# Layer 1 index scores and value projection: ReLU results and value products staged in SBUF rings, with the value low parts moved to the GpSimd engine

A Trainium2 kernel in raw Bass, reviewed for correctness before it was run.

## The reference

~~~python
import math
import jax, jax.numpy as jnp
from jax import lax
import numpy as np
D_MODEL = 1024
BATCH = 1
SEQ = 1024
DEPTH = 2
CHUNK = 64
Q_BLOCK = 128
F32 = jnp.float32
HEAD_DIM = 64
N_HEADS_SB = 8
N_HEADS_FOX = 8
FORGET_BIAS = 3.0
N_HEADS_DSA = 16
DSA_LATENT = 192
DSA_ROPE = 64
DSA_KEY_DIM = DSA_ROPE + DSA_LATENT
DSA_V_HEAD = 64
IDX_HEADS = 16
IDX_DIM = 64
IDX_TOPK = 256
IDX_SCALE = (IDX_HEADS * IDX_DIM) ** -0.5
ROPE_THETA = 500000.0
D_FF = 2816
CONV_WIDTH = 3
LN_EPS = 1e-5
ALPHA = (2 * DEPTH) ** 0.25
BETA = (8 * DEPTH) ** -0.25
W_IN_AB = 3 * (N_HEADS_SB + N_HEADS_FOX) * HEAD_DIM + N_HEADS_FOX
W_IN_C = N_HEADS_DSA * DSA_KEY_DIM + DSA_ROPE + DSA_LATENT + IDX_HEADS * IDX_DIM + IDX_DIM + IDX_HEADS
kernel_name = 'hybrid_stickbreak_fox_dsa_convffn'
def layer_norm(x, g, b):
    xf = x.astype(F32)
    mu = xf.mean(-1, keepdims=True)
    var = jnp.square(xf - mu).mean(-1, keepdims=True)
    y = (xf - mu) * lax.rsqrt(var + LN_EPS)
    return (y * g.astype(F32) + b.astype(F32)).astype(x.dtype)
def partial_rope(x, positions):
    d = x.shape[-1]
    rot = d // 4
    half = rot // 2
    freqs = ROPE_THETA ** (-jnp.arange(half, dtype=F32) / half)
    ang = positions.astype(F32)[..., None] * freqs
    ang = ang.reshape(ang.shape[:2] + (1,) * (x.ndim - 3) + (half,))
    cos, sin = jnp.cos(ang), jnp.sin(ang)
    xf = x.astype(F32)
    x1, x2, rest = xf[..., :half], xf[..., half:rot], xf[..., rot:]
    out = jnp.concatenate([x1 * cos - x2 * sin, x2 * cos + x1 * sin, rest], axis=-1)
    return out.astype(x.dtype)
def to_blocks(a):
    b, s = a.shape[:2]
    return a.reshape((b, s // Q_BLOCK, Q_BLOCK) + a.shape[2:]).swapaxes(0, 1)
def from_blocks(a):
    nb, b = a.shape[:2]
    return a.swapaxes(0, 1).reshape((b, nb * Q_BLOCK) + a.shape[3:])
def stick_breaking_attention(q, k, v):
    s_len, dh = q.shape[1], q.shape[3]
    scale = dh ** -0.5
    kf, vf = k.astype(F32), v.astype(F32)
    key_pos = jnp.arange(s_len)
    def block(args):
        i, qb = args
        qpos = i * Q_BLOCK + jnp.arange(Q_BLOCK)
        mask = key_pos[None, :] < qpos[:, None]
        z = jnp.einsum('bqhd,bshd->bhqs', qb.astype(F32), kf) * scale
        log_stay = jnp.where(mask, jax.nn.log_sigmoid(-z), 0.0)
        after = lax.cumsum(log_stay, axis=3, reverse=True) - log_stay
        w = jnp.where(mask, jnp.exp(jax.nn.log_sigmoid(z) + after), 0.0)
        return jnp.einsum('bhqs,bshd->bqhd', w, vf)
    out = lax.map(block, (jnp.arange(s_len // Q_BLOCK), to_blocks(q)))
    return from_blocks(out).astype(q.dtype)
def forgetting_attention(q, k, v, f_logit):
    s_len, dh = q.shape[1], q.shape[3]
    scale = dh ** -0.5
    kf, vf = k.astype(F32), v.astype(F32)
    cum = jnp.cumsum(jax.nn.log_sigmoid(f_logit.astype(F32)), axis=1)
    cum_k = cum.transpose(0, 2, 1)
    key_pos = jnp.arange(s_len)
    def block(args):
        i, qb, cq = args
        qpos = i * Q_BLOCK + jnp.arange(Q_BLOCK)
        mask = key_pos[None, :] <= qpos[:, None]
        logits = (jnp.einsum('bqhd,bshd->bhqs', qb.astype(F32), kf) * scale
                  + cq.transpose(0, 2, 1)[..., None] - cum_k[:, :, None, :])
        p = jax.nn.softmax(jnp.where(mask, logits, -jnp.inf), axis=-1)
        return jnp.einsum('bhqs,bshd->bqhd', p, vf)
    out = lax.map(block, (jnp.arange(s_len // Q_BLOCK), to_blocks(q), to_blocks(cum)))
    return from_blocks(out).astype(q.dtype)
def dsa_attention(q, k_lat, q_idx, k_idx, w_idx):
    s_len = q.shape[1]
    topk = min(IDX_TOPK, s_len // 4)
    scale = DSA_KEY_DIM ** -0.5
    klf, kif = k_lat.astype(F32), k_idx.astype(F32)
    key_pos = jnp.arange(s_len)
    def block(args):
        i, qb, qib, wb = args
        qpos = i * Q_BLOCK + jnp.arange(Q_BLOCK)
        visible = key_pos[None, :] < (qpos[:, None] // CHUNK + 1) * CHUNK
        idx_logits = jax.nn.relu(jnp.einsum('bqhd,bsd->bqhs', qib.astype(F32), kif))
        score = jnp.einsum('bqh,bqhs->bqs', wb.astype(F32), idx_logits) * IDX_SCALE
        score = jnp.where(visible[None], score, -jnp.inf)
        top_val, top_idx = lax.top_k(score, topk)
        valid = jnp.isfinite(top_val)
        k_sel = jax.vmap(lambda kb, ib: kb[ib])(klf, top_idx)
        logits = jnp.einsum('bqhd,bqkd->bqhk', qb.astype(F32), k_sel) * scale
        p = jax.nn.softmax(jnp.where(valid[:, :, None, :], logits, -jnp.inf), axis=-1)
        return jnp.einsum('bqhk,bqkc->bqhc', p, k_sel[..., DSA_ROPE:])
    out = lax.map(block, (jnp.arange(s_len // Q_BLOCK), to_blocks(q), to_blocks(q_idx), to_blocks(w_idx)))
    return from_blocks(out).astype(q.dtype)
def mixer_sb_fox(x, w_in, b_f, w_o):
    b, s, _ = x.shape
    gw = N_HEADS_SB * HEAD_DIM
    h = x @ w_in
    parts = jnp.split(h, [gw, 2 * gw, 3 * gw, 4 * gw, 5 * gw, 6 * gw], axis=-1)
    qa, ka, va = [p.reshape(b, s, N_HEADS_SB, HEAD_DIM) for p in parts[:3]]
    qb, kb, vb = [p.reshape(b, s, N_HEADS_FOX, HEAD_DIM) for p in parts[3:6]]
    f_logit = parts[6] + b_f
    oa = stick_breaking_attention(qa, ka, va).reshape(b, s, -1)
    ob = forgetting_attention(qb, kb, vb, f_logit).reshape(b, s, -1)
    return jnp.concatenate([oa, ob], axis=-1) @ w_o
def mixer_dsa(x, positions, w_in, w_uv, w_o):
    b, s, _ = x.shape
    h = x @ w_in
    c0 = N_HEADS_DSA * DSA_KEY_DIM
    c1 = c0 + DSA_ROPE
    c2 = c1 + DSA_LATENT
    c3 = c2 + IDX_HEADS * IDX_DIM
    c4 = c3 + IDX_DIM
    q, k_r, c_lat, q_idx, k_idx, w_idx = jnp.split(h, [c0, c1, c2, c3, c4], axis=-1)
    q = partial_rope(q.reshape(b, s, N_HEADS_DSA, DSA_KEY_DIM), positions)
    k_lat = partial_rope(jnp.concatenate([k_r, c_lat], axis=-1), positions)
    q_idx = partial_rope(q_idx.reshape(b, s, IDX_HEADS, IDX_DIM), positions)
    k_idx = partial_rope(k_idx, positions)
    ctx = dsa_attention(q, k_lat, q_idx, k_idx, w_idx)
    o = jnp.einsum('bshc,hcd->bshd', ctx, w_uv).reshape(b, s, -1)
    return o @ w_o
def conv_ffn(x, w_up, conv_w, conv_b, w_down):
    s = x.shape[1]
    gate, up = jnp.split(x @ w_up, 2, axis=-1)
    gp = jnp.pad(gate, ((0, 0), (CONV_WIDTH - 1, 0), (0, 0)))
    conv = conv_b + conv_w[0] * gp[:, 0:s]
    for j in range(1, CONV_WIDTH):
        conv = conv + conv_w[j] * gp[:, j:j + s]
    return (jax.nn.gelu(conv) * up) @ w_down
def setup_inputs(seed: int = 0) -> dict:
    key = jax.random.key(seed)
    ks = jax.random.split(key, 32)
    nrm = lambda k, shape, scale: jax.random.normal(k, shape, F32) * scale
    offsets = jax.random.randint(ks[1], (BATCH, 1), 0, 4096, dtype=jnp.int32)
    positions = (offsets + jnp.arange(SEQ, dtype=jnp.int32)[None, :]).astype(jnp.int32)
    inp = {'x': nrm(ks[0], (BATCH, SEQ, D_MODEL), 1.0), 'positions': positions}
    d_in = D_MODEL ** -0.5
    inp['l0_w_in'] = nrm(ks[2], (D_MODEL, W_IN_AB), d_in)
    inp['l0_b_f'] = FORGET_BIAS + nrm(ks[3], (N_HEADS_FOX,), 0.1)
    inp['l0_w_o'] = nrm(ks[4], (D_MODEL, D_MODEL), d_in * BETA)
    inp['l0_ln1_g'] = 1.0 + nrm(ks[5], (D_MODEL,), 0.02)
    inp['l0_ln1_b'] = nrm(ks[6], (D_MODEL,), 0.02)
    inp['l0_w_up'] = nrm(ks[7], (D_MODEL, 2 * D_FF), d_in)
    inp['l0_conv_w'] = nrm(ks[8], (CONV_WIDTH, D_FF), CONV_WIDTH ** -0.5)
    inp['l0_conv_b'] = nrm(ks[9], (D_FF,), 0.02)
    inp['l0_w_down'] = nrm(ks[10], (D_FF, D_MODEL), D_FF ** -0.5 * BETA)
    inp['l0_ln2_g'] = 1.0 + nrm(ks[11], (D_MODEL,), 0.02)
    inp['l0_ln2_b'] = nrm(ks[12], (D_MODEL,), 0.02)
    inp['l1_w_in'] = nrm(ks[13], (D_MODEL, W_IN_C), d_in)
    inp['l1_w_uv'] = nrm(ks[14], (N_HEADS_DSA, DSA_LATENT, DSA_V_HEAD), DSA_LATENT ** -0.5)
    inp['l1_w_o'] = nrm(ks[15], (N_HEADS_DSA * DSA_V_HEAD, D_MODEL), (N_HEADS_DSA * DSA_V_HEAD) ** -0.5 * BETA)
    inp['l1_ln1_g'] = 1.0 + nrm(ks[16], (D_MODEL,), 0.02)
    inp['l1_ln1_b'] = nrm(ks[17], (D_MODEL,), 0.02)
    inp['l1_w_up'] = nrm(ks[18], (D_MODEL, 2 * D_FF), d_in)
    inp['l1_conv_w'] = nrm(ks[19], (CONV_WIDTH, D_FF), CONV_WIDTH ** -0.5)
    inp['l1_conv_b'] = nrm(ks[20], (D_FF,), 0.02)
    inp['l1_w_down'] = nrm(ks[21], (D_FF, D_MODEL), D_FF ** -0.5 * BETA)
    inp['l1_ln2_g'] = 1.0 + nrm(ks[22], (D_MODEL,), 0.02)
    inp['l1_ln2_b'] = nrm(ks[23], (D_MODEL,), 0.02)
    return inp
def reference(x, positions,
              l0_w_in, l0_b_f, l0_w_o, l0_ln1_g, l0_ln1_b,
              l0_w_up, l0_conv_w, l0_conv_b, l0_w_down, l0_ln2_g, l0_ln2_b,
              l1_w_in, l1_w_uv, l1_w_o, l1_ln1_g, l1_ln1_b,
              l1_w_up, l1_conv_w, l1_conv_b, l1_w_down, l1_ln2_g, l1_ln2_b):
    mixer_params = [(l0_w_in, l0_b_f, l0_w_o), (l1_w_in, l1_w_uv, l1_w_o)]
    norm1 = [(l0_ln1_g, l0_ln1_b), (l1_ln1_g, l1_ln1_b)]
    ffn_params = [(l0_w_up, l0_conv_w, l0_conv_b, l0_w_down), (l1_w_up, l1_conv_w, l1_conv_b, l1_w_down)]
    norm2 = [(l0_ln2_g, l0_ln2_b), (l1_ln2_g, l1_ln2_b)]
    for i in range(DEPTH):
        if i % 2 == 0:
            m = mixer_sb_fox(x, *mixer_params[i])
        else:
            m = mixer_dsa(x, positions, *mixer_params[i])
        x = layer_norm(ALPHA * x + m, *norm1[i])
        x = layer_norm(ALPHA * x + conv_ffn(x, *ffn_params[i]), *norm2[i])
    return x
_drawn_inputs = setup_inputs
def setup_inputs(seed=0):
    import zlib
    import numpy as np
    out = dict(_drawn_inputs(seed))
    spreads = {}
    factors = {'l0_b_f': 64.0,
     'l0_conv_b': 8.0,
     'l0_ln2_g': 2.688,
     'l1_ln1_g': 2.785,
     'l1_ln1_b': 2.782,
     'l1_conv_b': 8.0,
     'l1_ln2_g': 7.971,
     'l1_ln2_b': 8.211}
    for name, (base, spread) in spreads.items():
        noise = np.random.default_rng([zlib.crc32(name.encode()), seed]).standard_normal(out[name].shape)
        drawn = base * np.exp(spread * noise) if base else spread * noise
        out[name] = __import__('jax').numpy.asarray(drawn.astype(out[name].dtype))
    for name, factor in factors.items():
        out[name] = (out[name] * factor).astype(out[name].dtype)
    return out
~~~

## The kernel before

This version passed the check below.

Parts that the change does not touch are left out, as marked.

~~~python
import numpy as np
from contextlib import ExitStack
import concourse.bass as bass
from concourse import mybir
F32 = mybir.dt.float32
BF16 = mybir.dt.bfloat16
I32 = mybir.dt.int32
ALU = mybir.AluOpType
ACT = mybir.ActivationFunctionType
AX = mybir.AxisListType
P = 128
D_MODEL = 1024
SEQ = 1024
DEPTH = 2
KT = D_MODEL // P
TB = SEQ // P
HALF = SEQ // 2
CHUNK = 64
HEAD_DIM = 64
N_SB = 8
N_FOX = 8
N_PAIRS = (N_SB + N_FOX) // 2
N_DSA = 16
LATENT = 192
ROPE = 64
KEY_DIM = ROPE + LATENT
IDX_HEADS = 16
IDX_DIM = 64
TOPK = min(256, SEQ // 4)
IDX_SCALE = float(IDX_HEADS * IDX_DIM) ** -0.5
SB_SCALE = float(HEAD_DIM) ** -0.5
DSA_SCALE = float(KEY_DIM) ** -0.5
THETA = 500000.0
D_FF = 2816
FT = D_FF // P
ALPHA = float((2 * DEPTH) ** 0.25)
LN_EPS = 1e-5
MASKED = -1e30
HIDDEN_SCORE = -1e38
TAKEN_SCORE = -3e38
SLOTS = 4
LATE_BLOCKS = list(range(TB // 2, TB))
EARLY_BLOCKS = list(range(TB // 2))
BLOCKS = LATE_BLOCKS + EARLY_BLOCKS
GROUP = TB // 2
STEPS = 16
TURN_LAG = {"sb": 3, "fox": 3}
# ... lines 48 to 52 left out
BATCHES = batches_through(STEPS - 1)
# ... lines 54 to 93 left out
def program(nc, t_in, out):
    with ExitStack() as ctx:
        start = (nc.sbuf_base + 63) // 64 * 64
        KB = 1024
# ... lines 98 to 109 left out
        def sem(name):
            return nc.alloc_semaphore(name)
# ... lines 112 to 136 left out
        ps = ctx.enter_context(nc.psum_tensor("ps", [P, 8, 512], F32))
        def banks(b):
            return ps[:, b:b + 2, :].rearrange("p a n -> p (a n)")
        w_loaded = [sem(f"w_loaded{s}") for s in range(SLOTS)]
# ... lines 141 to 279 left out
        tables = nc.dram_tensor("rope_tables", (4, P, SEQ), F32, kind="Internal").ap()
        cum_dram = nc.dram_tensor("cum_rows", (N_FOX, 3, SEQ), BF16, kind="Internal").ap()
# ... lines 282 to 288 left out
        CONST_STEPS, GATE_STEPS, QK_COPIES = 9, 10, 6
# ... lines 290 to 300 left out
        def start_scalar(act):
# ... lines 302 to 310 left out
            act.wait_ge(s_wf, 32)
            act.activation(gate_x[:, :], banks(0)[0:8, :], ACT.Identity, bias=gate_b[:, 0:1]).then_inc(s_gact, 1)
            act.wait_ge(s_gact, 1)
            act.activation(gate_a[:, :], gate_x[:, :], ACT.Abs).then_inc(s_gact, 1)
# ... lines 315 to 465 left out
        def proj_evac_lo(dve, e, pair):
            hi, lo, src = proj_dst(e, pair)
            dve.wait_ge(s_pjh, 6 * pair + e + 1)
            dve.tensor_tensor(lo, src, hi, ALU.subtract).then_inc(s_pjl, 1)
        def make_current_qk(act, hh, pair):
            wait_if(act, s_qk, STEPS * (pair - 1) + 8 * (hh + 1))
# ... lines 472 to 499 left out
        class Turning:
# ... lines 501 to 507 left out
            def turn(self, pe, pair, t, weights, ready):
                pe.wait_ge(weights, ready)
                for n, j0, m in batch_list(t):
                    wait_if(pe, self.lo, BATCHES * pair + n - 1)
                    for j in range(m):
                        dst, cols = ps[:, 5 + n % 2, j * P:(j + 1) * P], slice((j0 + j) * P, (j0 + j + 1) * P)
# ... lines 514 to 526 left out
            def write_lo(self, dve, pair, t):
                for n, j0, m in batch_list(t):
                    hi, lo, src = self.views(t, n, j0, m)
                    dve.wait_ge(self.hi, BATCHES * pair + n + 1)
                    dve.tensor_tensor(lo, src, hi, ALU.subtract).then_inc(self.lo, 1)
            def prob_free(self, pair, t):
                p, last = before(pair, t, 4)
# ... lines 534 to 542 left out
        def pair_tensor(pe, pair, kind, prev, project):
            for slot in slots_of(kind, prev, 5):
# ... lines 545 to 567 left out
                for part, cuts in enumerate((((0, 3), (0, 1)), ((3, TB), (1, TB // 2)))):
# ... lines 569 to 575 left out
                    if part == 0:
                        pe.wait_ge(turning.lo, BATCHES * p + batches_through(4 * group + 3))
                        wait_if(pe, s_ol, 4 * p + group)
                    for j in range(*cuts[g]):
# ... lines 580 to 659 left out
        def pair_vector(dve, pair, kind, prev, project):
            own = pair - N_SB // 2
            for slot in slots_of(kind, prev, 5):
# ... lines 663 to 682 left out
                if found:
                    p, group = found
                    hi, lo, rows, _ = mix_views(group, p)
                    dve.wait_ge(s_oh, 4 * p + group + 1)
                    dve.tensor_tensor(lo, ps[rows, 7, :], hi, ALU.subtract).then_inc(s_ol, 1)
                kind1, p1, t1 = trailing(pair, slot, kind, prev, 1)
                n1 = (query_block(t1) + 1) * P
# ... lines 690 to 834 left out
        PLAIN = 2
        SUMMED = FT - 2 * PLAIN
# ... lines 837 to 844 left out
        def back_and_norm(tag, feed, tiles, act_hi, act_lo, names, free_at, bank_of, next_feed, early, load_x=None,
# ... lines 846 to 977 left out
            def scalar_program(act):
                def deviation(i):
                    cell = ln_rstd[:, BLOCKS[i]:BLOCKS[i] + 1]
                    act.wait_ge(s_ve, TB * at + i + 1)
                    act.activation(cell, cell, ACT.Sqrt).then_inc(s_sd, 1)
                def highs(i):
                    act.wait_ge(s_nt, TB * at + i + 1)
# ... lines 985 to 1010 left out
            def vector_program(dve):
                def accumulate(i):
                    g, j, b = i // GROUP, i % GROUP, BLOCKS[i]
                    block_done(dve, g, j)
                    if load_x is not None:
                        dve.wait_ge(s_x[g], 16 * GROUP)
                    dve.scalar_tensor_tensor(x_res[:, b, :], x_res[:, b, :], ALPHA, banks(bank_of[j]), ALU.mult,
                                             ALU.add).then_inc(s_acc, 1)
                    dve.wait_ge(s_acc, TB * at + i + 1)
                    for h in range(2):
                        dve.bn_stats(ln_stats[:, b, 6 * h:6 * h + 6],
                                     x_res[:, b, h * HALF:(h + 1) * HALF]).then_inc(s_st, 1)
                    dve.wait_ge(s_st, 2 * TB * at + 2 * i + 2)
                    dve.bn_aggr(ln_mv[:, b, :], ln_stats[:, b, :]).then_inc(s_mv, 1)
# ... lines 1025 to 1038 left out
                def lows(i):
                    for h, (hi, lo, src) in enumerate(turned_views(i)):
                        dve.wait_ge(s_nh, 2 * TB * at + 2 * i + h + 1)
                        if spill is not None:
                            dve.wait_ge(s_nf, 2 * TB * layer + 2 * i + h + 1)
                        dve.tensor_tensor(lo, src, hi, ALU.subtract).then_inc(s_nl, 1)
                if rotary:
                    rotary_vector(dve)
# ... lines 1047 to 1079 left out
        side = Room(res_at)
        sums_hi, sums_lo = [[side(f"token_sum_{n}{q}", [P, 4, HALF], BF16) for q in range(3)] for n in ("hi", "lo")]
        mixed_hi, mixed_lo, last_hi, last_lo = [[None, None] for _ in range(4)]
        for a in range(2):
            last_hi[a], last_lo[a] = [side(f"up_operand_{n}{a}", [P, HALF], BF16) for n in ("hi", "lo")]
        mixed_hi[0], mixed_lo[0] = [side(f"mixed_{n}0", [P, SEQ], BF16) for n in ("hi", "lo")]
        assert side.at <= res_at + 32 * KB
        x_spilled = [nc.dram_tensor(f"x_spilled{n}", (P, TB, D_MODEL), F32, kind="Internal").ap() for n in range(2)]
        room = Room(after_hid)
        conv = [room(f"conv{a}", [P, SEQ], F32) for a in range(2)]
        first_product = [room(f"first_product{a}", [P, HALF], F32) for a in range(2)]
        shared, early_part = [room(n, [P, HALF], F32) for n in ("shared_part", "early_part")]
        mixed_hi[1], mixed_lo[1] = [room(f"mixed_{n}1", [P, SEQ], BF16) for n in ("hi", "lo")]
        conv_w = [sb(f"conv_w_up{n}", [P, FT * 4], F32, 2560) for n in range(2)]
        assert keep.at <= 2560
# ... lines 1095 to 1102 left out
        def feed_forward_up(layer, feed, conv_rows, next_feed):
            gate_late, gate_early, up_early, up_late = 1, 0, 2, 3
            late, early = slice(HALF, SEQ), slice(0, HALF)
            lower, upper = slice(0, 4), slice(4, KT)
            pairs0 = FT * layer
# ... lines 1108 to 1116 left out
            def gpsimd_program(pool):
# ... lines 1118 to 1130 left out
                for m in range(2 * PLAIN, FT):
                    a, i = place(m)
                    j = steps0 + m - 2 * PLAIN
                    lead, trail = 2 * a, 2 * a + 1
                    x, y = w_stage[lead][:, 0:HALF], w_stage[lead][:, HALF:SEQ]
                    z, w = w_stage[trail][:, 0:HALF], w_stage[trail][:, HALF:SEQ]
                    pool.wait_ge(w_loaded[lead], 16 * (feed.use(lead, i) + 1))
                    pool.wait_ge(s_wh, 2 * j + 1)
# ... lines 1139 to 1159 left out
            def tensor_program(pe):
# ... lines 1161 to 1174 left out
                for m in range(2 * PLAIN, FT):
                    a, i = place(m)
                    j = steps0 + m - 2 * PLAIN
                    lead, trail, base = 2 * a, 2 * a + 1, 4 * a
                    left, right = slice(0, HALF), slice(HALF, SEQ)
                    pe.wait_ge(s_wlo, 2 * j + 1)
                    pe.wait_ge(s_hm, pairs0 + m - 1)
# ... lines 1182 to 1207 left out
            def scalar_program(act):
# ... lines 1209 to 1223 left out
                def plain_operands(m):
# ... lines 1225 to 1231 left out
                    if m >= 2 * PLAIN + 2:
                        act.wait_ge(s_pu, 5 * (j - 2) + 4)
                    act.activation(last_hi[a][:, :], w_stage[trail][:, HALF:SEQ], ACT.Copy).then_inc(s_wh, 1)
                def mixed_operands(m):
                    a, i = place(m)
# ... lines 1237 to 1279 left out
            def vector_program(dve):
# ... lines 1281 to 1283 left out
                def taps(m):
                    a, i = place(m)
                    gate = banks(4 * a)
                    def tap(q):
                        return conv_w[layer][:, 4 * m + q:4 * m + q + 1]
# ... lines 1289 to 1299 left out
                def gated(m):
# ... lines 1301 to 1304 left out
                    else:
                        dve.wait_ge(s_cb, 7 * (steps0 + m - 2 * PLAIN) + 6)
                    dve.tensor_tensor(conv[a][:, :], conv[a][:, :], banks(4 * a + 2), ALU.mult).then_inc(s_hm, 1)
                def hidden_lo(m):
                    dve.wait_ge(s_hh, pairs0 + m + 1)
# ... lines 1310 to 1392 left out
        layer0 = [
# ... lines 1394 to 1398 left out
            back_and_norm("dn0", feed_down0, FT, hid_hi, hid_lo, (t_in["l0_ln2_g"], t_in["l0_ln2_b"]),
                          after_hid, (0, 4, 2, 6), feed_small, early_small(feed_small), after=up_products_done(0), load_x=x_spilled[0], rotary=True)]
        span = [(i + 1) * P for i in range(TB)]
        at_of = [sum(span[:i]) for i in range(TB)]
        picky = [i for i in range(TB) if (i + 1) * P > TOPK]
        sc_at = {i: at_of[i] - at_of[picky[0]] for i in picky}
        room = Room(arena)
        lat_hi, lat_lo = [room(n, [P, 2, SEQ], BF16) for n in ("lat_hi", "lat_lo")]
        hide = room("hide", [P, sum(span)], BF16)
        w_idx = room("w_idx", [P, TB, IDX_HEADS], F32)
        score = room("score", [P, sum(span[i] for i in picky)], F32)
        val_at = room.at
        rope_q = [room(n, [ROPE, SEQ], F32) for n in ("rope_q_cos", "rope_q_sin")]
        after_score = room.at
        rope_i = [room(n, [P, SEQ], F32) for n in ("rope_i_cos", "rope_i_sin")]
        qi = [[room(f"qi{b}{hh}", [P, SEQ], BF16) for hh in range(2)] for b in range(2)]
        ki_hi, ki_lo = [room(n, [P, SEQ], BF16) for n in ("ki_hi", "ki_lo")]
        strip_f = [room(f"strip_f{b}", [P, SEQ], F32) for b in range(2)]
        strip_w = [room(f"strip_w{b}", [P, SEQ], F32) for b in range(2)]
        s_tl5 = sem("tables_loaded")
        s_f5, s_c5, s_s5, s_a5, s_h5, s_l5 = [sem(n) for n in
            ("strip_copied", "strip_cos", "strip_sin", "strip_rotated", "strip_hi", "strip_lo")]
        s_sw5 = [sem(f"strip_swapped{b}") for b in range(2)]
        s_w5 = sem("w_idx_written")
        s_iq, s_ir, s_ia = sem("idx_product"), sem("idx_relu"), sem("idx_added")
        IDX_STEPS = 2 * len(picky)
        Q_BANK = (4, 6, 0, 2)
        SMALL_LOWS = 3
        def idx_step(g):
            s, t = g // IDX_STEPS, g % IDX_STEPS
            return s, t // len(picky), picky[t % len(picky)], 2 * (g % 2)
        def strip_bank(s):
# ... lines 1431 to 1435 left out
        def strip_unit(pe, feed, n, i, bank, k):
# ... lines 1437 to 1440 left out
            for m, (w, a) in enumerate(((wh, xt_hi), (wh, xt_lo), (wl, xt_hi))):
                for h in range(2):
                    mm = pe.matmul(ps[:, bank + h, :], w, a[:, k, h * HALF:(h + 1) * HALF],
                                   start=(k == 0 and m == 0), stop=(k == KT - 1 and m == 2))
            if k == KT - 1:
# ... lines 1446 to 1466 left out
            for s in range(KT):
                sine(strip_w[s % 2][:, :], rope_i[1][:, :], s % 2, swaps_through(s))
                if s < 4:
                    split_piece(pool, feed_qidx, s, 1)
                else:
                    split_piece(pool, feed_q, s - 4, 0)
        def index_tensor(pe):
            def scores(g):
                s, hh, i, bank = idx_step(g)
                if g % IDX_STEPS == 0:
                    pe.wait_ge(s_l5, strip_lows(s))
                if g >= 2:
                    pe.wait_ge(s_ia, g - 1)
                for c in range(0, span[i], 512):
                    w = min(512, span[i] - c)
                    for m, keys in enumerate((ki_hi, ki_lo)):
                        mm = pe.matmul(ps[:, bank + c // 512, 0:w], qi[s % 2][hh][:, i * P:(i + 1) * P],
                                       keys[:, c:c + w], start=(m == 0), stop=(m == 1))
                mm.then_inc(s_iq, 1)
            for s in range(KT):
                if s == 0:
                    pe.wait_ge(s_l5, 1)
                elif s == 1:
                    pe.wait_ge(s_w5, 2)
                else:
# ... lines 1492 to 1497 left out
            for r in range(2):
                pe.wait_ge(s_l5, strip_lows(KT - 2 + r))
                for k in range(KT):
                    strip_unit(pe, feed_q, r, 0, Q_BANK[r], k)
                    for t in range(IDX_STEPS * k // KT, IDX_STEPS * (k + 1) // KT):
                        scores(IDX_STEPS * (KT - 2 + r) + t)
        def index_scalar(act):
            def copy_strip(m, bank, b, heads, used, swapped, rotated):
                act.wait_ge(*used)
                wait_if(act, s_sw5[b], swapped)
                act.activation(strip_f[b][:, :], banks(bank), ACT.Copy).then_inc(s_f5, 1)
                act.wait_ge(s_f5, m + 1)
                wait_if(act, s_a5, rotated)
# ... lines 1511 to 1517 left out
            act.wait_ge(*small_used(2))
            act.activation(lat_hi[:, 1, :], banks(4), ACT.Copy).then_inc(s_h5, 1)
            act.wait_ge(*small_used(3))
            for h in range(2):
                src = ps[:, 6 + h, 0:4 * IDX_HEADS].rearrange("p (b n) -> p b n", b=4)
                act.activation(w_idx[:, 4 * h:4 * h + 4, :], src, ACT.Copy, scale=IDX_SCALE).then_inc(s_w5, 1)
            act.wait_ge(s_a5, 1)
            act.activation(ki_hi[:, :], banks(0), ACT.Copy).then_inc(s_h5, 1)
            act.wait_ge(s_a5, 2)
            act.activation(lat_hi[:, 0, :], banks(2), ACT.Copy).then_inc(s_h5, 1)
            def relu(g):
                s, hh, i, bank = idx_step(g)
                act.wait_ge(s_iq, g + 1)
                act.activation(banks(bank)[:, 0:span[i]], banks(bank)[:, 0:span[i]], ACT.Relu).then_inc(s_ir, 1)
            def highs(s):
                act.wait_ge(s_a5, 2 + s + 1)
                if s >= 2:
                    act.wait_ge(s_iq, IDX_STEPS * (s - 1))
                for hh in range(2):
                    rows = slice(hh * IDX_DIM, (hh + 1) * IDX_DIM)
                    act.activation(qi[s % 2][hh][rows, :], banks(strip_bank(s))[rows, :], ACT.Copy).then_inc(s_h5, 1)
            for s in range(KT):
                copy_strip(2 + s, strip_bank(s), s % 2, 2,
                           (w_used[feed_qidx.slot(s % 4)], feed_qidx.used(s % 4, s // 4) + 1),
                           swaps_through(s) - 64, s + 1)
                for t in range(IDX_STEPS):
# ... lines 1544 to 1551 left out
        def index_vector(dve):
            def cosine(m, bank, rows, tab):
                src = banks(bank)[0:rows, :]
                dve.wait_ge(s_f5, m + 1)
                dve.tensor_tensor(src, src, tab[0:rows, :], ALU.mult).then_inc(s_c5, 1)
            def rotate(m, bank, rows, b):
                src = banks(bank)[0:rows, :]
                dve.wait_ge(s_c5, m + 1)
                dve.wait_ge(s_s5, m + 1)
                dve.tensor_tensor(src, src, strip_w[b][0:rows, :], ALU.add).then_inc(s_a5, 1)
            def low(dst, hi, bank, n):
                dve.wait_ge(s_h5, n)
                dve.tensor_tensor(dst, banks(bank), hi, ALU.subtract).then_inc(s_l5, 1)
            dve.wait_ge(s_tl5, 64)
            cosine(0, 0, P, rope_i[0])
            cosine(1, 2, ROPE, rope_q[0])
            low(lat_lo[:, 1, :], lat_hi[:, 1, :], 4, 1)
            rotate(0, 0, P, 0)
            rotate(1, 2, ROPE, 1)
            low(ki_lo[:, :], ki_hi[:, :], 0, 2)
            low(lat_lo[:, 0, :], lat_hi[:, 0, :], 2, 3)
            dve.wait_ge(s_w5, 2)
            def add(g):
                s, hh, i, bank = idx_step(g)
                cell, src = score[:, sc_at[i]:sc_at[i] + span[i]], banks(bank)[:, 0:span[i]]
                w = w_idx[:, i, 2 * s + hh:2 * s + hh + 1]
                dve.wait_ge(s_ir, g + 1)
                if g < len(picky):
                    dve.tensor_scalar(cell, src, w, None, ALU.mult).then_inc(s_ia, 1)
                else:
                    dve.wait_ge(s_ia, g - len(picky) + 1)
                    dve.scalar_tensor_tensor(cell, src, w, cell, ALU.mult, ALU.add).then_inc(s_ia, 1)
            def lows(s):
                for hh in range(2):
                    rows = slice(hh * IDX_DIM, (hh + 1) * IDX_DIM)
                    other = slice((1 - hh) * IDX_DIM, (2 - hh) * IDX_DIM)
                    dve.wait_ge(s_h5, SMALL_LOWS + 2 * s + hh + 1)
                    dve.tensor_tensor(qi[s % 2][hh][other, :], banks(strip_bank(s))[rows, :],
                                      qi[s % 2][hh][rows, :], ALU.subtract).then_inc(s_l5, 1)
            for s in range(KT):
# ... lines 1592 to 1599 left out
            for t in range(IDX_STEPS):
                add(IDX_STEPS * (KT - 1) + t)
        q_dram = nc.dram_tensor("q_split", (2 * N_DSA, P, 2, SEQ), BF16, kind="Internal").ap()
        room = Room(after_score)
        q_now_at = (limit - 16 * KB) // 32 * 32
        q_room = Room(q_now_at)
        q_now = [q_room(f"q_now{h}", [P, 2, 2, SEQ], BF16) for h in range(2)]
        qs_f = [room(f"qs_f{b}", [P, SEQ], F32) for b in range(4)]
        qs_w = [room(f"qs_w{b}", [ROPE, SEQ], F32) for b in range(2)]
        after_qs = room.at
        q_out = [room(f"q_out{b}", [P, 2, SEQ], BF16) for b in range(4)]
        best = room("best", [P, len(picky), 8], F32)
        s_cp, s_cw6, s_co, s_si, s_ro, s_qh, s_ql = [sem(n) for n in
            ("q_copied", "q_swapped", "q_cos", "q_sin", "q_rotated", "q_hi_written", "q_lo_written")]
        assert room.at <= q_now_at
        s_q7 = [sem(f"q_now_loaded{h}") for h in range(2)]
        s_qst = [sem(f"q_stored{r}") for r in range(4)]
        s_top, s_rep, s_hide = sem("best_found"), sem("best_taken"), sem("hide_written")
        val_room = Room(val_at)
        val_hi, val_lo = [val_room(n, [P, TB, N_DSA, 64], BF16) for n in ("val_hi", "val_lo")]
        assert val_room.at <= after_qs
        s_val, s_vh, s_vl = sem("values_projected"), sem("values_hi_written"), sem("values_lo_written")
        VAL_CHUNKS = 2 * TB
        def chunk_bank(c):
            return (c + Q_BANK[0]) % 8 if c < 8 else c % 8
        def value_views(c):
            heads = slice(c % 2 * N_DSA // 2, (c % 2 + 1) * N_DSA // 2)
            return [v[:, c // 2, heads, :].rearrange("p h n -> p (h n)") for v in (val_hi, val_lo)] + [ps[:, chunk_bank(c), :]]
        def topk_sync(sp):
            def store(i):
                for r in range(4):
                    sp.wait_ge(s_ql, 4 * i + r + 1)
                    sp.dma_start(q_dram[4 * i + r], q_out[r][:, :, :]).then_inc(s_qst[r], 16)
            for n in range(4):
                load_piece(sp, feed_q, n, 1)
# ... lines 1635 to 1656 left out
        def topk_tensor(pe):
            pe.wait_ge(s_ia, IDX_STEPS * KT)
            for r in range(2, 4):
                products(pe, feed_q, r, 0, Q_BANK[r], xt_hi, xt_lo, 0, KT, True, True)
            with pe.Fori(1, feed_q.iters) as i:
                for r in range(4):
                    pe.wait_ge(s_cp, 4 * i + r - 3)
                    products(pe, feed_q, r, i, Q_BANK[r], xt_hi, xt_lo, 0, KT, True, True)
            for n in range(2):
                pe.wait_ge(w_split[feed_uv.slot(n)], feed_uv.use(n, 0) + 1)
            for c in range(VAL_CHUNKS):
                b, half = c // 2, c % 2
                if c < 8:
                    pe.wait_ge(s_cp, 4 * (feed_q.iters - 1) + c // 2 + 1)
                else:
                    pe.wait_ge(s_vl, (c + Q_BANK[0]) % 8 + 1)
                for n in range(2):
                    slot = feed_uv.slot(n)
                    cols = slice(half * HALF, (half + 1) * HALF)
                    for m, (a, w) in enumerate(((lat_hi, w_hi), (lat_lo, w_hi), (lat_hi, w_lo))):
                        mm = pe.matmul(ps[:, chunk_bank(c), :], a[:, n, b * P:(b + 1) * P], w[slot][:, cols],
                                       start=(n == 0 and m == 0), stop=(n == 1 and m == 2))
                    if n == 0 and c == VAL_CHUNKS - 1:
                        mm.then_inc(w_used[slot], 1)
                if c < VAL_CHUNKS - 1:
                    mm.then_inc(s_val, 1)
                else:
                    mm.then_inc(w_used[slot], 1)
        def value_done(eng, c):
            if c < VAL_CHUNKS - 1:
                eng.wait_ge(s_val, c + 1)
            else:
                eng.wait_ge(w_used[feed_uv.slot(1)], feed_uv.used(1, 0) + 1)
        def topk_scalar(act):
# ... lines 1691 to 1694 left out
            def finish(r, i):
                act.wait_ge(w_used[r], feed_q.used(r, i) + 1)
                act.wait_ge(s_ql, 4 * i)
                if r % 2 == 0:
                    act.activation(qs_w[r // 2][32:64, :], banks(Q_BANK[r])[0:32, :], ACT.Copy)
                    act.activation(qs_w[r // 2][0:32, :], banks(Q_BANK[r])[32:64, :], ACT.Copy).then_inc(s_cw6, 1)
                act.activation(qs_f[r][:, :], banks(Q_BANK[r]), ACT.Copy).then_inc(s_cp, 1)
                if r % 2 == 0:
                    act.wait_ge(s_ro, 2 * i + r // 2 + 1)
# ... lines 1704 to 1706 left out
                act.activation(q_out[r][:, 0, :], qs_f[r][:, :], ACT.Copy).then_inc(s_qh, 1)
            def split_values(n):
                slot = feed_uv.slot(n)
                act.wait_ge(w_loaded[slot], 16 * (feed_uv.use(n, 0) + 1))
                act.wait_ge(w_used[slot], feed_uv.used(n, 0))
                act.activation(w_hi[slot][:, :], w_stage[slot][:, :], ACT.Copy).then_inc(w_cast[slot], 1)
            over_strips(act, split, finish, split_values)
            act.wait_ge(s_ql, 4 * feed_q.iters)
            for c in range(VAL_CHUNKS):
                hi, _, src = value_views(c)
                value_done(act, c)
                act.activation(hi, src, ACT.Copy).then_inc(s_vh, 1)
        def topk_gpsimd(pool):
            def split(r, i):
                pool.wait_ge(w_loaded[r], 16 * (feed_q.use(r, i) + 1))
                pool.wait_ge(w_used[r], feed_q.used(r, i))
                pool.wait_ge(w_cast[r], feed_q.use(r, i) + 1)
                pool.tensor_tensor(w_lo[r][:, :], w_stage[r][:, :], w_hi[r][:, :], ALU.subtract).then_inc(w_split[r], 1)
            def finish(r, i):
                if r % 2 == 0:
                    f, w = qs_f[r][0:ROPE, :], qs_w[r // 2][:, :]
                    m = 2 * i + r // 2
                    pool.wait_ge(s_cw6, m + 1)
                    pool.tensor_tensor(w, w, rope_q[1][:, :], ALU.mult).then_inc(s_si, 1)
                    pool.wait_ge(s_cp, 4 * i + r + 1)
# ... lines 1732 to 1734 left out
                    pool.tensor_tensor(f, f, w, ALU.add).then_inc(s_ro, 1)
                pool.wait_ge(s_qh, 4 * i + r + 1)
                pool.tensor_tensor(q_out[r][:, 1, :], qs_f[r][:, :], q_out[r][:, 0, :],
                                   ALU.subtract).then_inc(s_ql, 1)
            def split_values(n):
                slot = feed_uv.slot(n)
                pool.wait_ge(w_loaded[slot], 16 * (feed_uv.use(n, 0) + 1))
                pool.wait_ge(w_used[slot], feed_uv.used(n, 0))
                pool.wait_ge(w_cast[slot], feed_uv.use(n, 0) + 1)
                pool.tensor_tensor(w_lo[slot][:, :], w_stage[slot][:, :], w_hi[slot][:, :],
                                   ALU.subtract).then_inc(w_split[slot], 1)
            over_strips(pool, split, finish, split_values)
        def topk_vector(dve):
            dve.wait_ge(s_ia, IDX_STEPS * KT)
            for i in picky:
                end = sc_at[i] + span[i]
                dve.memset(score[0:CHUNK, end - CHUNK:end], HIDDEN_SCORE).then_inc(s_rep, 1)
            with dve.Fori(0, TOPK // 8) as n:
                wait_apart(dve, (s_rep, len(picky)), (s_rep, len(picky) * (n + 1)))
                for c, i in enumerate(picky):
                    dve.max(best[:, c, :], score[:, sc_at[i]:sc_at[i] + span[i]]).then_inc(s_top, 1)
                wait_apart(dve, (s_top, len(picky)), (s_top, len(picky) * (n + 1)))
                for c, i in enumerate(picky):
                    cell = score[:, sc_at[i]:sc_at[i] + span[i]]
                    dve.match_replace(cell, best[:, c, :], cell, TAKEN_SCORE).then_inc(s_rep, 1)
            dve.wait_ge(s_rep, len(picky) * (TOPK // 8 + 1))
            for i in range(TB):
                cell = hide[:, at_of[i]:at_of[i] + span[i]]
                if i in picky:
                    dve.tensor_scalar(cell, score[:, sc_at[i]:sc_at[i] + span[i]], -2e38, MASKED, ALU.is_gt,
                                      ALU.mult).then_inc(s_hide, 1)
                else:
                    dve.memset(cell, 0.0).then_inc(s_hide, 1)
                    dve.wait_ge(s_hide, i + 1)
            for i in range(TB):
                if i not in picky:
                    end = at_of[i] + span[i]
                    dve.memset(hide[0:CHUNK, end - CHUNK:end], MASKED).then_inc(s_hide, 1)
            for c in range(VAL_CHUNKS):
                hi, lo, src = value_views(c)
                dve.wait_ge(s_vh, c + 1)
                dve.tensor_tensor(lo, src, hi, ALU.subtract).then_inc(s_vl, 1)
        room = Room(arena + 8 * KB + (sum(span) * 2 + 31) // 32 * 32)
        prob7 = [room(f"prob7_{b}", [P, SEQ], F32) for b in range(4)]
        assert room.at <= val_at
        room = Room(after_qs)
        pt7_hi, pt7_lo = [[room(f"pt7_{n}{b}", [P, TB, P], BF16) for b in range(4)] for n in ("hi", "lo")]
        ctx = room("ctx", [P, TB, P], F32)
        v_now = [[room(f"v_now_{n}{hh}", [P, TB, 64], BF16) for n in ("hi", "lo")] for hh in range(2)]
        sum7, inv7 = [room(n, [P, 2, TB], F32) for n in ("sum7", "inv7")]
        assert room.at <= q_now_at
        t_qk, t_mx, t_nm, t_ex, t_ri = [sem(n) for n in
            ("lat_scores", "lat_masked_max", "lat_neg_max", "lat_exp", "lat_inverse")]
        t_tn, t_hi, t_lo = sem("lat_turned"), sem("lat_turned_hi"), sem("lat_turned_lo")
# ... lines 1789 to 1791 left out
        SUMS_LAG, PV_LAG, SCALE_LAG, CTX_LAG = 2, 4, 5, 6
# ... lines 1793 to 1797 left out
        def half_views(t, pair):
            cols = slice(HALF, SEQ) if t == 11 else slice(0, HALF)
            return xt_hi[:, pair, cols], xt_lo[:, pair, cols], ps[:, quad_bank(t), :]
        def quad_bank(t):
# ... lines 1802 to 1808 left out
        def latent_tensor(pe, pair, kind, prev):
            for slot in lat_slots(kind):
                if kind:
                    t, i, hh = slot, query_block(slot), slot // 8
                    n = span[i]
                    if t % 8 == 0:
                        pe.wait_ge(s_q7[hh], 16 * (pair + 1))
# ... lines 1816 to 1852 left out
                if t is not None:
                    if prev is None and t == 0:
                        pe.wait_ge(s_vl, VAL_CHUNKS)
                    pe.wait_ge(t_ex, STEPS * p + t + 1)
                    for n, j0, m in batch_list(t):
# ... lines 1858 to 1862 left out
        def latent_scalar(act, pair, kind, prev):
            for slot in lat_slots(kind):
# ... lines 1865 to 1877 left out
                if t is not None:
                    i, hh = query_block(t), t // 8
                    n = span[i]
                    act.wait_ge(t_nm, STEPS * p + t + 1)
                    act.activation(prob7[t % 4][:, 0:n], prob7[t % 4][:, 0:n], ACT.Exp, scale=DSA_SCALE,
                                   bias=neg_max[:, t % 4:t % 4 + 1],
                                   accum_out=sum7[:, hh, i:i + 1]).then_inc(t_ex, 1)
        def latent_vector(dve, pair, kind, prev):
            for slot in lat_slots(kind):
                p, t = steps_behind(dve, pair, slot, kind, prev, SUMS_LAG + 1)
                if t is not None:
                    for n, j0, m in batch_list(t):
                        hi, lo, src = turned_views(t, n, j0, m)
                        dve.wait_ge(t_hi, BATCHES * p + n + 1)
                        dve.tensor_tensor(lo, src, hi, ALU.subtract).then_inc(t_lo, 1)
                if kind:
                    t, i = slot, query_block(slot)
                    n = span[i]
                    last = before(pair, t, 4)
                    wait_apart(dve, (t_qk, 1), (t_qk, STEPS * pair + t + 1),
                               (t_tn, BATCHES * last[0] + batches_through(last[1])))
                    dve.tensor_tensor_reduce(prob7[t % 4][:, 0:n], banks(2 * (t % 2))[:, 0:n],
                                             hide[:, at_of[i]:at_of[i] + n], 1.0, 3.0 * MASKED, ALU.add,
                                             ALU.max, row_max[:, t % 4:t % 4 + 1]).then_inc(t_mx, 1)
# ... lines 1902 to 1917 left out
                if t in (11, 15):
                    hi, lo, src = half_views(t, p)
                    dve.wait_ge(s_uph, 2 * p + (t == 15) + 1)
                    dve.tensor_tensor(lo, src, hi, ALU.subtract).then_inc(s_upl, 1)
        def all_latent_pairs(eng, each):
            each(eng, 0, "latent", None)
# ... lines 1924 to 1937 left out
        def attend_gpsimd(pool):
            def values_now(hh, pair):
                for dst, src in zip(v_now[hh], (val_hi, val_lo)):
                    pool.tensor_copy(dst[:, :, :].unsqueeze(2), src[:, :, bass.ds(2 * pair + hh, 1), :]).then_inc(s_vn, 1)
            pool.wait_ge(s_vl, VAL_CHUNKS)
            for hh in range(2):
                values_now(hh, 0)
            split_first(pool, feed_o1)
            with pool.Fori(1, N_PAIRS) as pair:
                for hh in range(2):
                    pool.wait_ge(t_pv, STEPS * (pair - 1) + 8 * (hh + 1))
                    values_now(hh, pair)
        def attend_tensor(pe):
            pe.wait_ge(s_vl, VAL_CHUNKS - 4)
            all_latent_pairs(pe, latent_tensor)
        def attend_scalar(act):
            for r in range(4):
                act.wait_ge(s_qst[r], 16 * feed_q.iters)
            all_latent_pairs(act, latent_scalar)
        def attend_vector(dve):
            dve.wait_ge(s_ql, 4 * feed_q.iters)
            dve.wait_ge(s_hide, 2 * TB - len(picky))
            all_latent_pairs(dve, latent_vector)
        up1 = feed_forward_up(1, feed_up1, t_in["l1_conv"], feed_down1)
        run_phases(
            *layer0,
            phase(index_sync, index_gpsimd, index_tensor, index_scalar, index_vector),
            phase(topk_sync, topk_gpsimd, topk_tensor, topk_scalar, topk_vector),
            phase(attend_sync, attend_gpsimd, attend_tensor, attend_scalar, attend_vector),
# ... lines 1967 to 1989 left out
def kernel(**inputs):
# ... lines 1991 to 2034 left out
    for name, v in d.items():
        arrays[f"in_{name}"] = v
        t_in[name] = nc.dram_tensor(f"in_{name}", v.shape, mybir.dt.from_np(v.dtype), kind="ExternalInput").ap()
    out = nc.dram_tensor("out", (TB, P, D_MODEL), F32, kind="ExternalOutput").ap()
# ... lines 2039 to 2042 left out
~~~

## The change

The change releases PSUM banks earlier in the index and top-k phases. ScalarE now writes each ReLU result into a four-deep SBUF ring, `positive`, so TensorE can reuse a score bank once the ReLU has read it instead of waiting for VectorE's add. In the value projection ScalarE also copies each product to a four-deep ring, `val_f`. GpSimd then subtracts the high part from that copy, which frees VectorE from the value loop while its top-k search runs.

~~~diff
--- before.py
+++ after.py
@@ -1414,8 +1414,9 @@
         qi = [[room(f"qi{b}{hh}", [P, SEQ], BF16) for hh in range(2)] for b in range(2)]
         ki_hi, ki_lo = [room(n, [P, SEQ], BF16) for n in ("ki_hi", "ki_lo")]
         strip_f = [room(f"strip_f{b}", [P, SEQ], F32) for b in range(2)]
         strip_w = [room(f"strip_w{b}", [P, SEQ], F32) for b in range(2)]
+        positive = [room(f"positive{b}", [P, SEQ], F32) for b in range(4)]
         s_tl5 = sem("tables_loaded")
         s_f5, s_c5, s_s5, s_a5, s_h5, s_l5 = [sem(n) for n in
             ("strip_copied", "strip_cos", "strip_sin", "strip_rotated", "strip_hi", "strip_lo")]
         s_sw5 = [sem(f"strip_swapped{b}") for b in range(2)]
@@ -1475,9 +1476,9 @@
                 s, hh, i, bank = idx_step(g)
                 if g % IDX_STEPS == 0:
                     pe.wait_ge(s_l5, strip_lows(s))
                 if g >= 2:
-                    pe.wait_ge(s_ia, g - 1)
+                    pe.wait_ge(s_ir, g - 1)
                 for c in range(0, span[i], 512):
                     w = min(512, span[i] - c)
                     for m, keys in enumerate((ki_hi, ki_lo)):
                         mm = pe.matmul(ps[:, bank + c // 512, 0:w], qi[s % 2][hh][:, i * P:(i + 1) * P],
@@ -1527,9 +1528,11 @@
             act.activation(lat_hi[:, 0, :], banks(2), ACT.Copy).then_inc(s_h5, 1)
             def relu(g):
                 s, hh, i, bank = idx_step(g)
                 act.wait_ge(s_iq, g + 1)
-                act.activation(banks(bank)[:, 0:span[i]], banks(bank)[:, 0:span[i]], ACT.Relu).then_inc(s_ir, 1)
+                if g >= 4:
+                    act.wait_ge(s_ia, g - 3)
+                act.activation(positive[g % 4][:, 0:span[i]], banks(bank)[:, 0:span[i]], ACT.Relu).then_inc(s_ir, 1)
             def highs(s):
                 act.wait_ge(s_a5, 2 + s + 1)
                 if s >= 2:
                     act.wait_ge(s_iq, IDX_STEPS * (s - 1))
@@ -1572,9 +1575,9 @@
             low(lat_lo[:, 0, :], lat_hi[:, 0, :], 2, 3)
             dve.wait_ge(s_w5, 2)
             def add(g):
                 s, hh, i, bank = idx_step(g)
-                cell, src = score[:, sc_at[i]:sc_at[i] + span[i]], banks(bank)[:, 0:span[i]]
+                cell, src = score[:, sc_at[i]:sc_at[i] + span[i]], positive[g % 4][:, 0:span[i]]
                 w = w_idx[:, i, 2 * s + hh:2 * s + hh + 1]
                 dve.wait_ge(s_ir, g + 1)
                 if g < len(picky):
                     dve.tensor_scalar(cell, src, w, None, ALU.mult).then_inc(s_ia, 1)
@@ -1608,8 +1611,9 @@
         qs_w = [room(f"qs_w{b}", [ROPE, SEQ], F32) for b in range(2)]
         after_qs = room.at
         q_out = [room(f"q_out{b}", [P, 2, SEQ], BF16) for b in range(4)]
         best = room("best", [P, len(picky), 8], F32)
+        val_f = [room(f"val_f{b}", [P, HALF], F32) for b in range(4)]
         s_cp, s_cw6, s_co, s_si, s_ro, s_qh, s_ql = [sem(n) for n in
             ("q_copied", "q_swapped", "q_cos", "q_sin", "q_rotated", "q_hi_written", "q_lo_written")]
         assert room.at <= q_now_at
         s_q7 = [sem(f"q_now_loaded{h}") for h in range(2)]
@@ -1618,8 +1622,9 @@
         val_room = Room(val_at)
         val_hi, val_lo = [val_room(n, [P, TB, N_DSA, 64], BF16) for n in ("val_hi", "val_lo")]
         assert val_room.at <= after_qs
         s_val, s_vh, s_vl = sem("values_projected"), sem("values_hi_written"), sem("values_lo_written")
+        s_vf = sem("values_copied")
         VAL_CHUNKS = 2 * TB
         def chunk_bank(c):
             return (c + Q_BANK[0]) % 8 if c < 8 else c % 8
         def value_views(c):
@@ -1668,9 +1673,9 @@
                 b, half = c // 2, c % 2
                 if c < 8:
                     pe.wait_ge(s_cp, 4 * (feed_q.iters - 1) + c // 2 + 1)
                 else:
-                    pe.wait_ge(s_vl, (c + Q_BANK[0]) % 8 + 1)
+                    pe.wait_ge(s_vf, (c + Q_BANK[0]) % 8 + 1)
                 for n in range(2):
                     slot = feed_uv.slot(n)
                     cols = slice(half * HALF, (half + 1) * HALF)
                     for m, (a, w) in enumerate(((lat_hi, w_hi), (lat_lo, w_hi), (lat_hi, w_lo))):
@@ -1715,8 +1720,11 @@
             for c in range(VAL_CHUNKS):
                 hi, _, src = value_views(c)
                 value_done(act, c)
                 act.activation(hi, src, ACT.Copy).then_inc(s_vh, 1)
+                if c >= 4:
+                    act.wait_ge(s_vl, c - 3)
+                act.activation(val_f[c % 4][:, :], src, ACT.Copy).then_inc(s_vf, 1)
         def topk_gpsimd(pool):
             def split(r, i):
                 pool.wait_ge(w_loaded[r], 16 * (feed_q.use(r, i) + 1))
                 pool.wait_ge(w_used[r], feed_q.used(r, i))
@@ -1743,8 +1751,13 @@
                 pool.wait_ge(w_cast[slot], feed_uv.use(n, 0) + 1)
                 pool.tensor_tensor(w_lo[slot][:, :], w_stage[slot][:, :], w_hi[slot][:, :],
                                    ALU.subtract).then_inc(w_split[slot], 1)
             over_strips(pool, split, finish, split_values)
+            for c in range(VAL_CHUNKS):
+                hi, lo, _ = value_views(c)
+                pool.wait_ge(s_vh, c + 1)
+                pool.wait_ge(s_vf, c + 1)
+                pool.tensor_tensor(lo, val_f[c % 4][:, :], hi, ALU.subtract).then_inc(s_vl, 1)
         def topk_vector(dve):
             dve.wait_ge(s_ia, IDX_STEPS * KT)
             for i in picky:
                 end = sc_at[i] + span[i]
@@ -1769,12 +1782,8 @@
             for i in range(TB):
                 if i not in picky:
                     end = at_of[i] + span[i]
                     dve.memset(hide[0:CHUNK, end - CHUNK:end], MASKED).then_inc(s_hide, 1)
-            for c in range(VAL_CHUNKS):
-                hi, lo, src = value_views(c)
-                dve.wait_ge(s_vh, c + 1)
-                dve.tensor_tensor(lo, src, hi, ALU.subtract).then_inc(s_vl, 1)
         room = Room(arena + 8 * KB + (sum(span) * 2 + 31) // 32 * 32)
         prob7 = [room(f"prob7_{b}", [P, SEQ], F32) for b in range(4)]
         assert room.at <= val_at
         room = Room(after_qs)
@@ -1950,8 +1959,9 @@
         def attend_tensor(pe):
             pe.wait_ge(s_vl, VAL_CHUNKS - 4)
             all_latent_pairs(pe, latent_tensor)
         def attend_scalar(act):
+            act.wait_ge(s_vl, VAL_CHUNKS)
             for r in range(4):
                 act.wait_ge(s_qst[r], 16 * feed_q.iters)
             all_latent_pairs(act, latent_scalar)
         def attend_vector(dve):
~~~

## The check

The check is the build for the chip, then a run in the instruction-level simulator with its race detector on. The run must end, and the outputs must be finite and agree with the reference within bounds. The ways it can end:

A. it passes
B. a data race: two accesses to the same memory (SBUF, PSUM or DRAM) that nothing orders, a PSUM bank conflict among them
C. a semaphore race: a wait that different increments can meet, or an increment or clear that is not ordered with a wait and can change what the wait sees
D. deadlock or hang: instructions wait on each other for ever, whether the build finds the cycle, the simulator stops, or the run times out
E. NaN or inf turns up in an output or on the way
F. wrong values: finite, but they differ from the reference by more than the check allows
G. a read of memory that was never written or still holds another tile's data, or an access out of bounds
H. the build refuses the kernel: no space, an operand or instruction that the hardware rules do not allow, or a check of the builder such as low-precision accumulation
I. the chip stops the program with an error

## The review, before the run

**Index ring.** ScalarE writes `positive[g % 4]` and VectorE reads it after `dve.wait_ge(s_ir, g + 1)`. A slot is rewritten after `act.wait_ge(s_ia, g - 3)`, the increment of `add(g - 4)`, which is the slot's last reader. Both sides use `0:span[i]` for the same `g`, so nothing unwritten is read.

**Score banks.** `scores(g)` uses bank `2 * (g % 2)` and waits for `s_ir >= g - 1`, so `relu(g - 2)` has read the bank. VectorE no longer touches these banks for scores. Its early reads of banks 0 and 2 (`ki_lo`, `lat_lo`) are still covered by the `s_l5` wait at the first score.

**Deadlock in the index phase.** Before, `relu(g)` already depended on `add(g - 2)` through TensorE. It now needs only `add(g - 4)`. The new graph is weaker, so it adds no cycle.

**Overlays of `positive`.** It lies 36 to 52 KiB above `after_score`.
- It overlays `q_out[3]` (36 to 40), `best` (from 40) and `val_f`.
- ScalarE can now run ahead of the last adds, so this place needs care.
- The early `finish(0, 0)` and `finish(1, 0)` write only `qs_f`, `qs_w`, `q_out[0]` and `q_out[1]`, all below 32 KiB.
- `finish(3, 0)` waits for the product of strip 3. TensorE issues that only after `pe.wait_ge(s_ia, IDX_STEPS * KT)`, that is 96, so `q_out[3]` is safe.
- `best` belongs to VectorE, which waits for the same 96. `val_f` comes after all of `s_ql`.
- If `positive` reaches `q_now`, the loads there need stored queries, which is far later.
- Users of this memory in the previous phase finish before `xt` is complete, and so before the first score.

**Value banks.** For `c >= 8` the bank `c % 8` was last used by chunk `(c + 4) % 8`, and the wait is that number plus one on `s_vf`. For c=8 that is 5, for c=11 it is 8, for c=12 it is 1. The high copy precedes the `val_f` copy in ScalarE's queue, so `s_vf` covers both reads. `finish` already relies on this in-order completion.

**Value ring.** Chunk `c` rewrites `val_f[c % 4]` after `s_vl >= c - 3`, so GpSimd has finished chunk `c - 4`. GpSimd waits for both `s_vh` and `s_vf`. It reaches this loop after its own strips, and ScalarE enters after `s_ql`, so the chain moves: at c=4 ScalarE needs only chunk 0. All 16 increments of `s_vl` come from one engine.

**`val_lo` on GpSimd.** It overlays `qs_f[2]`, `qs_f[3]` and `qs_w`. The wait on `s_vh` follows ScalarE's wait for all of `s_ql`, so those reads have ended. The operands are all SBUF. The Trainium skill's GPSIMD page rules out PSUM for this engine, and the `val_f` copy meets that rule.

**Entry to attention.**
- `val_f` overlays `ctx`, `v_now`, `sum7` and `inv7`. GpSimd waits for `s_vl` 16 before `v_now`. ScalarE has the new wait for 16 before its `accum_out`. VectorE's `inv7` follows `t_ex`, and `ctx` follows TensorE's wait for 16.
- TensorE's wait for `VAL_CHUNKS - 4` = 12 clears banks 0 to 3. Chunks 12 to 15 are in banks 4 to 7.
- VectorE now arrives earlier, but its first writes there wait for `t_qk`. `prob7` overlays only `score` and `w_idx`, which VectorE itself has finished.

**Space.** `val_f` takes the top-k room to `after_qs` + 24 KiB + 192 bytes, against 24 KiB + 128 already accepted for attention. The feed-forward room suggests over 1 KiB of slack. `positive` ends about 12 KiB below the lowest `limit` that the accepted attention layout implies.

**Numerics.** The arithmetic is unchanged. The copies are fp32 and the subtraction has the same operands.

**Least trust:** the overlays around `q_out[3]`, `val_f` and `sum7`, and the top-k space assertion, since the `Room` and `limit` lines are not shown.

Chances: A 86%, B 6%, C 1%, D 2%, E 0.5%, F 1%, G 0.5%, H 2.5%, I 0.5%.

Forecast: A

## The result

The version passed the check. It also gave the right result on a Trainium2 chip.

## An earlier try

An earlier version of this change failed with a data race:

~~~text
RaceCondition: Single-core race (core 0)
WRITE(sum7_218) without proper synchronization with prior op READ(val_f3_198) which is Pool instruction #574, but this WRITE is only synchronized with Pool instructions through #570.
Prior Instruction I-2019 :  PL TensorTensor wait:S[values_copied]>=16 out=[dt.bfloat16@val_lo_200_set+7680:[[8192, 128], [1, 512]]] in=[dt.float32@val_f3_198_set:[[512, 128], [1, 512]], dt.bfloat16@val_hi_199_set+7680:[[8192, 128], [1, 512]]] op=AluOpType.subtract  update:S[values_lo_written]++1
Current Instruction I-19289 : ACT Activation wait:S[lat_neg_max]>=1 out=[dt.float32@prob7_0_201_set:[[1024, 128], [1, 1024]], dt.float32@sum7_218_set+7:[[16, 128], [1, 1]]] in=[dt.float32@prob7_0_201_set:[[1024, 128], [1, 1024]], dt.float32@neg_max_57_set:[[4, 128], [1, 1]], 0.0625, 0] func=ActivationFunctionType.Exp  update:S[lat_exp]++1
~~~

From that version to this one:

~~~diff
--- before.py
+++ after.py
@@ -1954,18 +1954,19 @@
             split_first(pool, feed_o1)
             with pool.Fori(1, N_PAIRS) as pair:
                 for hh in range(2):
                     pool.wait_ge(t_pv, STEPS * (pair - 1) + 8 * (hh + 1))
                     values_now(hh, pair)
         def attend_tensor(pe):
             pe.wait_ge(s_vl, VAL_CHUNKS - 4)
             all_latent_pairs(pe, latent_tensor)
         def attend_scalar(act):
+            act.wait_ge(s_vl, VAL_CHUNKS)
             for r in range(4):
                 act.wait_ge(s_qst[r], 16 * feed_q.iters)
             all_latent_pairs(act, latent_scalar)
         def attend_vector(dve):
             dve.wait_ge(s_ql, 4 * feed_q.iters)
             dve.wait_ge(s_hide, 2 * TB - len(picky))
             all_latent_pairs(dve, latent_vector)
         up1 = feed_forward_up(1, feed_up1, t_in["l1_conv"], feed_down1)
         run_phases(
~~~

## Which parts matter

Each of these was run through the same check:

- the change without its part at lines 1479 to 1531 (from `pe.wait_ge(s_ia, g - 1)`) of the kernel before: read memory that it had not written, or went out of bounds ("RuntimeError: Attempt to read data for sbuf tensor positive0_178 (id: 135) accessed memory that's potentially conflicting with /   - hid_lo_129 (line 102, ")
- the change without its part at lines 1719 to 1747 (from `def topk_gpsimd(pool):`) of the kernel before: deadlocked ("DeadlockException: Deadlock detected! / simulate(): machine quiescent with 52 timeline(s) still parked — deadlock: /   core 0 I-11758: parked on DeviceAcquire { device: Engine { engine: PE, component: WAIT_STAGE }, role: OTHER, parts: DeviceParts { mask: 65535, mode: 0 } }")

## Why

**Why it holds at the entry to attention.** The attention room starts at `after_qs`, and the top-k room runs on past that point; the offsets below count from it.
- Top-k places `q_out` (16 KiB), `best` (192 bytes for the six blocks in `picky`) and `val_f` (8 KiB). `val_f[3]` therefore runs from 22 KiB + 192 to 24 KiB + 192.
- Attention places `pt7` (16 KiB), `ctx` (4 KiB), `v_now` (4 KiB) and then `sum7` at 24 KiB. So `sum7` lies under the tail of `val_f[3]`.

ScalarE's Exp writes `sum7` through `accum_out`. GpSimd's chunk 15 reads `val_f[3]`. In this version ScalarE opens attention with `act.wait_ge(s_vl, VAL_CHUNKS)`, so all sixteen subtractions are done first.

The earlier try decides this point, because that line is its only difference, and it raced on exactly this pair. The prior operation waits for `values_copied` at 16 and writes `val_lo` at offset 7680 = 15 × 512, so it is chunk 15. The Exp waits for `lat_neg_max` at 1, so it is pair 0, step 0.

Without the line, two paths gave ScalarE knowledge of GpSimd: its own `act.wait_ge(s_vl, c - 3)` at c=15, and TensorE's `VAL_CHUNKS - 4`. Both stop at 12, which is chunk 11. That fits the tool's "only synchronized with Pool instructions through #570" if each chunk takes one Pool number, which the message does not state. VectorE, which comes between scores and Exp, waits for `s_ql` and `s_hide`, and neither counts a value chunk.

**Index ring.** `relu(g)` writes `positive[g % 4]`, and `add(g)` reads it after `s_ir` reaches g + 1. TensorE may refill a score bank after `s_ir` reaches g − 1, since ScalarE is the bank's last reader. With the lines 1479 to 1531 put back as before, ScalarE wrote the PSUM bank and VectorE still read `positive`. The simulator refused the read of `positive0` and reported its bytes as potentially conflicting with `hid_lo`. So the writer and the reader have to move together. Dropping only `act.wait_ge(s_ia, g - 3)` would let `relu(g)` overwrite a slot that `add(g - 4)` may still be reading (not run).

**Value loop.** In code order, ScalarE's copy of chunk 4 gives the fifth `s_vf`. TensorE's chunk 8 waits for it with `pe.wait_ge(s_vf, (c + Q_BANK[0]) % 8 + 1)`, and ScalarE's `value_done(act, 8)` comes after that. From GpSimd the copy of chunk 4 needs no more than `s_vl` at 1, which comes from chunk 0, and that chunk's waits in the loop are for chunk 0's two copies. So the loop advances.

The part at 1719 to 1747 holds both the ScalarE copies and the GpSimd loop. Without it nothing increments `s_vf` or `s_vl`. TensorE then waits at chunk 8 for a copy that no instruction makes, and ScalarE waits for chunk 8's product. The message shows an instruction parked on PE's `WAIT_STAGE`; that the wait which blocks is chunk 8's comes from reading the code.

GpSimd's own wait for `s_vf` guards `val_f` against a read before the copy (not run without it). The arithmetic is the same fp32 subtraction as before.

**Not settled.** No run isolates the ring waits `g - 3` and `c - 3`, or the weaker TensorE wait of 12 at the attention entry. Several lines of the attention phase are left out, so the ordering of `ctx` and `inv7` rests on the pass and on the lines shown.

## On a chip

This version also gave the right result on a Trainium2 chip, so for these inputs the simulator's verdict was borne out. Whether the change is faster is not shown. The Trainium skill's SBUF page says a VectorE instruction with two SBUF inputs contends with a GpSimd instruction that reads SBUF, which the index adds now can do while GpSimd splits weights.

## The review in hindsight

The forecast was right. The deciding step was "`val_f` overlays `ctx`, `v_now`, `sum7` and `inv7`", followed by "ScalarE has the new wait for 16 before its `accum_out`". The review laid the two rooms over each other and then asked, for each later writer, which wait covers GpSimd's last read. The earlier try failed at precisely that pair, and only because that wait was absent. Naming `val_f` and `sum7` among the places of least trust was also right.

The check that the value ring moves, "at c=4 ScalarE needs only chunk 0", and the check of `s_vf` counts against TensorE's chunks 8, 11 and 12 agree with the pass. The deadlocked run shows that the copies and the GpSimd loop, taken together, are needed; it does not test those counts.

One thing could have been said more fully. The review treats the new wait as present and sufficient, but does not say that the other paths, ScalarE's own ring wait and TensorE's 12, stop at chunk 11. That arithmetic shows why the line is needed and not merely cautious.

## What to carry to other kernels

When work moves to another engine, look for later code that was ordered only because the old engine came between. Here the new `val_f` put GpSimd's reads under `sum7`, VectorE no longer ended the value loop, and ScalarE's write to `sum7` needed a wait that covers GpSimd's last read; this version puts it on ScalarE. When a new ring buffer is added to a reused memory room, lay its byte range over the next phase's tiles. Check every slot's last reader against each new writer, because a reuse wait like this one leaves as many trips uncovered as the ring has slots.
